# A change to a kernel

A Trainium2 kernel in Tile for eight cores. Each change is traced through the code before it is run; then its result is given, and at the end why.

## The inputs

From the reference program:

~~~python
D_MODEL = 1024
BATCH = 1
SEQ = 1024
DEPTH = 1
D_MIX = D_MODEL
D_A = D_MIX // 2
D_B = D_MIX - D_A
HEAD_DIM = 64
N_GROUPS_A = D_A // HEAD_DIM
N_GROUPS_B = D_B // HEAD_DIM
K_SHORT = 3
K_CONFORMER = 31
K_FFN = 3
D_FF = 2816
D_IN = 3 * D_A + 2 * D_B
RMS_EPS = 1e-6
LN_EPS = 1e-5
kernel_name = "hybrid_shortconv_conformer_convffn_block"
_drawn_inputs = setup_float32
def setup_float32(seed: int = 0) -> dict:
    key = jax.random.key(0)
    ks = jax.random.split(key, 16)
    f32 = jnp.float32
    def nrm(k, shape, scale):
        return jax.random.normal(k, shape, f32) * scale
    return {
        "x": jax.random.normal(ks[0], (BATCH, SEQ, D_MODEL), f32),
        "norm_mix_g": 1.0 + nrm(ks[1], (DEPTH, D_MODEL), 0.05),
        "w_in": nrm(ks[2], (DEPTH, D_MODEL, D_IN), D_MODEL ** -0.5),
        "conv_a_w": nrm(ks[3], (DEPTH, K_SHORT, D_A), K_SHORT ** -0.5),
        "conv_b_w": nrm(ks[4], (DEPTH, K_CONFORMER, D_B), K_CONFORMER ** -0.5),
        "conv_b_b": nrm(ks[5], (DEPTH, D_B), 0.02),
        "ln_b_g": 1.0 + nrm(ks[6], (DEPTH, D_B), 0.05),
        "ln_b_b": nrm(ks[7], (DEPTH, D_B), 0.02),
        "w_out": nrm(ks[8], (DEPTH, D_MIX, D_MODEL), D_MIX ** -0.5),
        "norm_ffn_g": 1.0 + nrm(ks[9], (DEPTH, D_MODEL), 0.05),
        "w_gate": nrm(ks[10], (DEPTH, D_MODEL, D_FF), D_MODEL ** -0.5),
        "w_up": nrm(ks[11], (DEPTH, D_MODEL, D_FF), D_MODEL ** -0.5),
        "conv_ffn_w": nrm(ks[12], (DEPTH, K_FFN, D_FF), K_FFN ** -0.5),
        "w_down": nrm(ks[13], (DEPTH, D_FF, D_MODEL), D_FF ** -0.5),
        "norm_final_g": 1.0 + nrm(ks[14], (D_MODEL,), 0.05),
    }
def setup_float32(seed=0):
    import zlib
    import numpy as np
    out = dict(_drawn_inputs(seed))
    spreads = {}
    factors = {'conv_b_b': 4.19, 'ln_b_b': 7.642}
    for name, (base, spread) in spreads.items():
        noise = np.random.default_rng([zlib.crc32(name.encode()), seed]).standard_normal(out[name].shape)
        drawn = base * np.exp(spread * noise) if base else spread * noise
        out[name] = __import__('jax').numpy.asarray(drawn.astype(out[name].dtype))
    for name, factor in factors.items():
        out[name] = (out[name] * factor).astype(out[name].dtype)
    return out
def setup_inputs():
    return {k: jnp.asarray(v).astype(jnp.bfloat16) for k, v in setup_float32(0).items()}
~~~

## The kernel

This version passes the check below.

~~~python
import concourse.bass as bass
from concourse import mybir
from concourse.libnrt import (
    TRN2_NUM_CORES_PER_NODE as NODE,
    PhysicalAddress,
    get_dma_mask_from_physical,
    logical_to_physical_core_id,
)
from concourse.kernels.custom_comms.operand import DstId, remote_transfer
BF = mybir.dt.bfloat16
F32 = mybir.dt.float32
ACT = mybir.ActivationFunctionType
ALU = mybir.AluOpType
S, D, DFF = 1024, 1024, 2816
HALO = 16
NT = 288
XP = 96
NB = 130
NF = 11
KD = D // 128
DQ = D // 4
def input_shard_spec():
    return {
        "conv_a_w": (None, None, "hbm"),
        "conv_b_w": (None, None, "hbm"),
        "conv_b_b": (None, "hbm"),
        "w_gate": (None, None, "hbm"),
        "w_up": (None, None, "hbm"),
        "conv_ffn_w": (None, None, "hbm"),
        "w_down": (None, "hbm", None),
    }
def _phys(arm, r):
    lg = arm.logical - arm.logical % 8 + r
    return logical_to_physical_core_id(lg, arm.node_id_4 & 1, trn_type="TRN2")
def _split_engines(src, dsts, per):
    taken, masks = 0, []
    for d in dsts:
        free = get_dma_mask_from_physical(src, d) & ~taken
        mine = [e for e in range(16) if free >> e & 1][:per]
        assert len(mine) == per
        m = sum(1 << e for e in mine)
        taken |= m
        masks.append(m)
    return masks
def kernel(tc, ins, outs):
    nc = tc.nc
    out = outs[0]
    PE, V, A, G, SP = nc.tensor, nc.vector, nc.scalar, nc.gpsimd, nc.sync
    ET = mybir.EngineType
    I = {k: v for k, v in ins.items()}
    with (
        tc.tile_pool(name="cst", bufs=1) as cst,
        tc.tile_pool(name="wts", bufs=1) as wts,
        tc.tile_pool(name="act", bufs=1) as act,
        tc.tile_pool(name="wrk", bufs=3) as wrk,
        tc.tile_pool(name="wrk2", bufs=2) as wrk2,
        tc.psum_pool(name="psb", bufs=8) as psb,
        tc.manual_schedule(engines={ET.SP, ET.PE, ET.Pool}),
    ):
        def bank(shape, dt=F32):
            return psb.tile(shape, dt, name="bank", tag="bank")
        xt = [act.tile([XP, D], BF, name=f"xt{j}") for j in range(3)]
        xo = act.tile([65, 2, D], BF, name="xo")
        wi = {s: wts.tile([128, KD, 256], BF, name=f"wi{s}") for s in range(5)}
        wo = wts.tile([128, 8, D], BF, name="wo")
        FC = [(0, 2), (2, 4), (4, 6), (6, 8), (8, 11)]
        wg = [wts.tile([128, KD, (b - a) * 128], BF, name=f"wg{a}") for a, b in FC]
        wu = [wts.tile([128, KD, (b - a) * 128], BF, name=f"wu{a}") for a, b in FC]
        wd = [wts.tile([128, (b - a), D], BF, name=f"wd{a}") for a, b in FC]
        NVB = 49
        vrG = cst.tile([8, 128], BF, name="vrG")
        vrA = cst.tile([8, 128], BF, name="vrA")
        vrB = cst.tile([NVB, 128], BF, name="vrB")
        cw = cst.tile([32, 256], BF, name="cw")
        gfin = cst.tile([128, DQ], BF, name="gfin")
        mask = cst.tile([128, NB], F32, name="mask")
        zero_d = nc.inline_tensor(__import__("numpy").zeros((128, 1), dtype="float32"), name="zcol")
        A.preload_act_table_set("silu_and_others")
        wz = cst.tile([128, 512], BF, name="wz")
        V.memset(wz[:], 0.0)
        V.memset(xt[0][0:HALO, :], 0.0)
        idf = cst.tile([128, 128], F32, name="idf")
        G.memset(cw[:].bitcast(F32), 0.0)
        G.memset(idf[:], 1.0)
        G.affine_select(out=idf[:], in_=idf[:], pattern=[[-1, 128]], compare_op=ALU.is_equal,
                        fill=0.0, base=0, channel_multiplier=1)
        G.memset(xt[2][64:XP, :].bitcast(F32), 0.0)
        G.memset(xo[0:1, 0, :].bitcast(F32), 0.0)
        G.memset(xo[64:65, 1, :].bitcast(F32), 0.0)
        idb = cst.tile([128, 128], BF, name="idb")
        V.tensor_copy(idb[:], idf[:])
        onf = cst.tile([128, 128], F32, name="onf")
        V.memset(onf[:], 1.0)
        onb = cst.tile([128, 128], BF, name="onb")
        V.memset(onb[:], 1.0)
        onl = cst.tile([128, 128], BF, name="onl")
        V.memset(onl[:], 1.0 / 512)
        nhalf = cst.tile([128, 4], F32, name="nhalf")
        V.memset(nhalf[:], -0.5)
        epl = cst.tile([1, 65], F32, name="epl")
        V.memset(epl[:], 512 * 1e-5)
        V.memset(mask[:], 1.0)
        w_in = I["w_in"][0].rearrange("(k p) (s h c) -> s h p k c", p=128, s=5, h=2)
        w_out = I["w_out"][0].rearrange("(b j p) d -> b p j d", b=4, p=128)
        x = I["x"][0]
        SEG_H, SEG_BG, SEG_CG, SEG_V, SEG_G = range(5)
        for arm in tc.SwitchCoreId([ET.SP], n=NODE):
            r = arm.logical % 8
            base = 256 * (r // 2) - HALO
            for j in (1, 0, 2):
                lo, hi = base + XP * j, base + XP * (j + 1)
                a, b = max(lo, 0), min(hi, S)
                SP.dma_start(out=xt[j][a - lo:b - lo, :], in_=x[a:b, :])
        def rows(vec):
            return vec.rearrange("(o n) -> o n", n=128)
        def rows2(mat):
            return mat.rearrange("t (o n) -> (t o) n", n=128)
        A.dma_start(out=vrG[:], in_=rows(I["norm_mix_g"][0]))
        A.dma_start(out=cw[0:31, :], in_=I["conv_b_w"][0])
        A.dma_start(out=vrA[0:6, :], in_=rows2(I["conv_a_w"][0]))
        A.dma_start(out=vrA[6:8, :], in_=rows(I["conv_b_b"][0]))
        for arm in tc.SwitchCoreId([ET.SP], n=NODE):
            r = arm.logical % 8
            q, h = r // 2, r % 2
            for s in (SEG_G, SEG_V, SEG_H, SEG_CG, SEG_BG):
                SP.dma_start(out=wi[s][:], in_=w_in[s, h])
            b0 = 256 * q + 128 * h - 1
            for a in range(2):
                lo = b0 + 65 * a
                c, d = max(lo, 0), min(lo + 65, S)
                SP.dma_start(out=xo[c - lo:d - lo, a, :], in_=x[c:d, :])
            if r == 0:
                SP.dma_start(out=mask[:, 0:1], in_=zero_d[:])
            if r == 7:
                SP.dma_start(out=mask[:, NB - 1:NB], in_=zero_d[:])
        offB = {"gf": 0, "lg": 8, "lb": 12, "cf0": 16, "cf1": 16 + NF, "cf2": 16 + 2 * NF}
        SP.dma_start(out=vrB[8:12, :], in_=rows(I["ln_b_g"][0]))
        SP.dma_start(out=vrB[12:16, :], in_=rows(I["ln_b_b"][0]))
        SP.dma_start(out=vrB[0:8, :], in_=rows(I["norm_ffn_g"][0]))
        SP.dma_start(out=vrB[16:49, :], in_=rows2(I["conv_ffn_w"][0]))
        for b in (2, 3, 0, 1):
            SP.dma_start(out=wo[:, 2 * b:2 * b + 2, :], in_=w_out[b])
        wgs = I["w_gate"][0].rearrange("(k p) c -> p k c", p=128)
        wus = I["w_up"][0].rearrange("(k p) c -> p k c", p=128)
        wds = I["w_down"][0].rearrange("(f p) d -> p f d", p=128)
        LD = []
        for c, (a, b) in enumerate(FC):
            LD.append(SP.dma_start(out=wg[c][:], in_=wgs[:, :, a * 128:b * 128]))
            LD.append(SP.dma_start(out=wu[c][:], in_=wus[:, :, a * 128:b * 128]))
        for c, (a, b) in enumerate(FC):
            LD.append(SP.dma_start(out=wd[c][:], in_=wds[:, a:b, :]))
        def after(later, earlier, why):
            tc.add_manual_dep(later.ins, earlier.ins.name,
                              mybir.DependencyInfo(mybir.DependencyClass.Sync, mybir.DependencyReason.DATA),
                              reason=why)
        for n in range(5, len(LD)):
            after(LD[n], LD[n - 3], "short DMA queue")
        for s in range(4):
            SP.dma_start(out=gfin[32 * s:32 * s + 32, :],
                         in_=I["norm_final_g"][DQ * s:DQ * s + DQ].partition_broadcast(32))
        CV = act.tile([128, 4, NB], BF, name="CV")
        YA = act.tile([128, 4, NB], BF, name="YA")
        HP = act.tile([128, KD, NB], BF, name="HP")
        DR = act.tile([128, 2, 512], BF, name="DR")
        res = act.tile([128, 4, 8, DQ], BF, name="res")
        with tc.collective(replica_groups=[list(range(8))],
                           shared_outs=[CV[:], YA[:], HP[:], DR[:], res[:]], sems=9) as cc:
            s_cv, s_ya, s_h, s_d0, s_d1, *s_f = cc.sems
            pz = bank([128, 512])
            for _ in range(7):
                PE.matmul(pz[:], wz[:, 0:128], wz[:], start=True, stop=True, skip_group_check=True)
            def columns(src, n, name):
                pv = bank([128, n], BF)
                PE.transpose(pv[:], src[:], idb[:n, :n])
                v = cst.tile([128, n], F32, name=name)
                V.tensor_copy(v[:], pv[:])
                return v
            xT = act.tile([128, KD, NT], BF, name="xT")
            ssq = act.tile([XP, 3], F32, name="ssq")
            junk = act.tile([128, D], BF, name="junk")
            pw = bank([128, 8, 8])
            for n, j in enumerate((1, 0, 2)):
                pt = bank([128, KD, XP], BF)
                for k in range(KD):
                    PE.transpose(pt[:, k, :], xt[j][:, k * 128:(k + 1) * 128], idb[:XP, :XP])
                if n == 0:
                    vG = columns(vrG, 8, "vG")
                for k in range(0, KD, 4):
                    V.tensor_tensor(xT[:, k:k + 4, XP * j:XP * (j + 1)], pt[:, k:k + 4, :],
                                    vG[:, k:k + 4].unsqueeze(2).to_broadcast([128, 4, XP]), ALU.mult)
                A.activation(junk[:XP, :], xt[j][:], ACT.Square, accum_out=ssq[:, j:j + 1])
                if n == 1:
                    for g in range(8):
                        for s in range(4):
                            PE.matmul(pw[32 * s:32 * s + 32, g, :], cw[:, 32 * g:32 * g + 32],
                                      idb[0:32, s:s + 29:4], start=True, stop=True,
                                      tile_position=(0, 32 * s), skip_group_check=True)
            vA = columns(vrA, 8, "vA")
            ms = act.tile([XP, 3], F32, name="ms")
            V.tensor_scalar(ms[:], ssq[:], 1.0 / D, 1e-6, ALU.mult, ALU.add)
            rs = act.tile([XP, 3], F32, name="rs")
            G.tensor_tensor(rs[:], ms[:], nhalf[:XP, :3], ALU.pow)
            m32 = cst.tile([128, 32], F32, name="m32")
            V.tensor_reduce(m32[:], idf[:].rearrange("p (j c) -> p c j", c=32), mybir.AxisListType.X, ALU.add)
            wst = cst.tile([128, 64], F32, name="wst")
            A.copy(wst[:], pw[:].rearrange("p g k -> p (g k)"))
            W4 = cst.tile([128, 64, 32], BF, name="W4")
            for i in range(2):
                G.tensor_tensor(W4[:, 32 * i:32 * i + 32, :],
                                wst[:, 32 * i:32 * i + 32].unsqueeze(2).to_broadcast([128, 32, 32]),
                                m32[:].unsqueeze(1).to_broadcast([128, 32, 32]), ALU.mult)
            def proj(seg, i, lo=0, hi=NT, mid=None):
                p = bank([128, NT])
                for k in range(KD):
                    PE.matmul(p[:, lo:hi], wi[seg][:, k, 128 * i:128 * (i + 1)], xT[:, k, lo:hi],
                              start=(k == 0), stop=(k == KD - 1))
                    if mid and k == 3:
                        mid()
                return p
            NW = 286
            u4 = act.tile([128, 8, NW], BF, name="u4")
            Yt = act.tile([128, 4, 258], BF, name="Yt")
            R = act.tile([128, NT], F32, name="R")
            R2 = act.tile([128, NT], F32, name="R2")
            U = []
            def gated(i):
                pg = proj(SEG_G, i)
                if i == 0:
                    pr = bank([128, NT])
                    for j in range(3):
                        dg = wrk.tile([XP, XP], F32, name="dg")
                        V.tensor_scalar_mul(dg[:], idf[:XP, :XP], rs[:, j:j + 1])
                        PE.matmul(pr[:, XP * j:XP * (j + 1)], onf[:XP, :], dg[:], start=True, stop=True)
                    V.tensor_copy(R[:], pr[:])
                    G.tensor_tensor(R2[:], R[:], R[:], ALU.mult)
                gt = wrk2.tile([128, NT], BF, name="gt")
                V.tensor_tensor(gt[:], pg[:], R[:], ALU.mult)
                th = wrk2.tile([128, NT], BF, name="th")
                A.activation(th[:], gt[:], ACT.Tanh, scale=0.5)
                pv_ = proj(SEG_V, i)
                vr = wrk2.tile([128, NT], BF, name="vr")
                V.scalar_tensor_tensor(vr[:], pv_[:], 0.5, R[:], ALU.mult, ALU.mult)
                u = act.tile([128, NT + 4], BF, name=f"u{i}")
                G.memset(u[:, NT:], 0.0)
                V.scalar_tensor_tensor(u[:, :NT], th[:], 1.0, vr[:], ALU.add, ALU.mult)
                U.append(u)
            def replicate(i):
                for g in range(4):
                    pu = bank([128, NW])
                    for s in range(4):
                        PE.matmul(pu[32 * s:32 * s + 32, :], idb[:, 32 * g:32 * g + 32], U[i][:, s:s + NW],
                                  start=True, stop=True, tile_position=(0, 32 * s), skip_group_check=True)
                    if g % 2 == 0:
                        A.copy(u4[:, 4 * i + g, :], pu[:])
                    else:
                        V.tensor_copy(u4[:, 4 * i + g, :], pu[:])
            def conv_b(i):
                pc = bank([128, 258])
                for k in range(8):
                    for g in range(4):
                        PE.matmul(pc[32 * g:32 * g + 32, :], W4[:, (4 * i + g) * 8 + k, :],
                                  u4[:, 4 * i + g, 4 * k:4 * k + 258], start=(k == 0), stop=(k == 7),
                                  tile_position=(0, 32 * g), skip_group_check=True)
                A.activation(Yt[:, 2 + i, :], pc[:], ACT.Identity, bias=vA[:, 6 + i:7 + i])
            def pair_send(idx, dst, sem):
                for arm in tc.SwitchCoreId([ET.Pool], n=NODE):
                    r = arm.logical % 8
                    h = r % 2
                    me, pa = _phys(arm, r), _phys(arm, r ^ 1)
                    masks = _split_engines(me, [me, me, pa, pa], 4)
                    tr = []
                    for t, (m, d) in enumerate(zip(masks, (me, me, pa, pa))):
                        a = PhysicalAddress.from_phys(d)
                        blk = h if t < 2 else 1 - h
                        j = t % 2
                        tr.append(remote_transfer(
                            dst_ids=[DstId(rid=a.rid, pnc=a.pnc)], dma_engine_mask=m, remote_sem=sem.sem,
                            src=Yt[:, idx + j, 128 * blk:128 * blk + NB],
                            dst=dst[:, 2 * h + j, :]))
                    cc.remote_dma_fused(tr)
                cc.wait_inc(sem, 16, acquire=[dst[:]])
            C4 = [None, None]
            HH = [None, None]
            def a_h(i):
                ph = proj(SEG_H, i, 14, 274)
                hh = wrk2.tile([128, 260], F32, name="hh")
                V.tensor_tensor(hh[:], ph[:, 14:274], R2[:, 14:274], ALU.mult)
                HH[i] = hh
            def a_cg(i, mid=None):
                pc = proj(SEG_CG, i, 14, 274, mid)
                ch = wrk2.tile([128, 260], BF, name="ch")
                V.tensor_tensor(ch[:], pc[:, 14:274], HH[i][:], ALU.mult)
                c1 = wrk2.tile([128, 258], F32, name="c1", tag="cx")
                A.activation(c1[:], ch[:, 0:258], ACT.Copy, scale=vA[:, 0 + i:1 + i])
                c2 = wrk2.tile([128, 258], F32, name="c2", tag="cy")
                V.scalar_tensor_tensor(c2[:], ch[:, 1:259], vA[:, 2 + i:3 + i], c1[:], ALU.mult, ALU.add)
                c3 = wrk2.tile([128, 258], F32, name="c3", tag="cx")
                V.scalar_tensor_tensor(c3[:], ch[:, 2:260], vA[:, 4 + i:5 + i], c2[:], ALU.mult, ALU.add)
                c4 = wrk2.tile([128, 258], F32, name="c4")
                G.tensor_tensor(c4[:], c3[:], R[:, 15:273], ALU.mult)
                C4[i] = c4
            def a_bg(i):
                pb = proj(SEG_BG, i, 15, 273)
                V.tensor_tensor(Yt[:, i, :], pb[:, 15:273], C4[i][:], ALU.mult)
            def col_sums(pc, m, src, ch, extra=None):
                for a in range(2):
                    for j in range(ch):
                        PE.matmul(pc[:, m, a:a + 1], src[:, j, 65 * a:65 * a + 65], onb[:, 0:1],
                                  start=(j == 0), stop=(j == ch - 1 and not extra), skip_group_check=True)
                    if extra:
                        PE.matmul(pc[:, m, a:a + 1], extra[:], onf[0:1, 0:1], start=False, stop=True,
                                  skip_group_check=True)
            def to_all(rc, nm):
                pb = bank([128, NB])
                for a in range(2):
                    dg = act.tile([65, 65], F32, name=f"dg_{nm}{a}")
                    V.tensor_scalar_mul(dg[:], idf[:65, :65], rc[:, a:a + 1])
                    PE.matmul(pb[:, 65 * a:65 * a + 65], onf[:65, :], dg[:], start=True, stop=True)
                return pb
            gated(0)
            gated(1)
            replicate(0)
            a_h(0)
            replicate(1)
            conv_b(0)
            conv_b(1)
            pair_send(2, CV, s_cv)
            a_cg(0)
            a_h(1)
            sq = act.tile([128, 4, NB], BF, name="sq")
            sqi = A.activation(sq[:], CV[:], ACT.Square)
            after(LD[0], sqi, "exchange first")
            pcl = bank([65, 2, 2])
            pst = bank([128, NB])
            rcl = act.tile([65, 2], F32, name="rcl")
            cen = act.tile([128, 4, NB], BF, name="cen")
            def ln_stats():
                col_sums(pcl, 0, CV, 4)
                col_sums(pcl, 1, sq, 4, epl)
                for j in range(4):
                    PE.matmul(pst[:], onl[:], CV[:, j, :], start=(j == 0), stop=(j == 3), skip_group_check=True)
                m2 = act.tile([65, 2], F32, name="m2")
                A.activation(m2[:], pcl[:, 0, :], ACT.Square, scale=1.0 / 512)
                ve = act.tile([65, 2], F32, name="ve")
                V.scalar_tensor_tensor(ve[:], pcl[:, 1, :], 1.0 / 512, m2[:], ALU.mult, ALU.subtract)
                vx = act.tile([65, 2], F32, name="vx")
                V.tensor_scalar_max(vx[:], ve[:], 1e-5)
                G.tensor_tensor(rcl[:], vx[:], nhalf[:65, 0:2], ALU.pow)
                mu = act.tile([128, NB], F32, name="mu")
                A.copy(mu[:], pst[:])
                V.tensor_tensor(cen[:], CV[:], mu[:].unsqueeze(1).to_broadcast([128, 4, NB]), ALU.subtract)
            a_cg(1, ln_stats)
            a_bg(0)
            a_bg(1)
            pair_send(0, YA, s_ya)
            got = act.tile([1, 1], BF, name="got")
            after(LD[2], G.tensor_copy(got[:], YA[0:1, 0, 0:1]), "exchange first")
            vB = columns(vrB, NVB, "vB")
            def colB(name, i):
                return vB[:, offB[name] + i:offB[name] + i + 1]
            lr = to_all(rcl, "ln")
            DT = [(0, 3), (3, 6), (6, 8)]
            XM = [bank([128, b - a, NB]) for a, b in DT]
            def xm(dt):
                return XM[dt // 3][:, dt % 3, :]
            for dt in range(8):
                for a in range(2):
                    PE.matmul(xm(dt)[:, 65 * a:65 * a + 65], xo[:, a, dt * 128:(dt + 1) * 128], idb[:65, :65],
                              start=(dt % 3 == 0 and a == 0), stop=False, skip_group_check=True)
            nrm = act.tile([128, 4, NB], BF, name="nrm")
            YB = act.tile([128, 4, NB], BF, name="YB")
            for j in range(0, 4, 2):
                V.tensor_tensor(nrm[:, j:j + 2, :], cen[:, j:j + 2, :],
                                lr[:].unsqueeze(1).to_broadcast([128, 2, NB]), ALU.mult)
            for j in range(4):
                A.activation(YB[:, j, :], nrm[:, j, :], ACT.Silu, bias=colB("lb", j), scale=colB("lg", j))
                for dt in range(8):
                    PE.matmul(xm(dt), wo[:, 4 + j, dt * 128:(dt + 1) * 128], YB[:, j, :], start=False, stop=False,
                              skip_group_check=True)
            hT = act.tile([128, KD, NB], BF, name="hT")
            hs = act.tile([128, KD, NB], BF, name="hs")
            xr = act.tile([128, KD, NB], BF, name="xr")
            for b, (a, e) in enumerate(DT):
                for j in range(4):
                    for dt in range(a, e):
                        PE.matmul(xm(dt), wo[:, j, dt * 128:(dt + 1) * 128], YA[:, j, :], start=False,
                                  stop=(j == 3), skip_group_check=True)
                V.tensor_tensor(hT[:, a:e, :], XM[b][:],
                                vB[:, a:e].unsqueeze(2).to_broadcast([128, e - a, NB]), ALU.mult)
                A.activation(hs[:, a:e, :], XM[b][:], ACT.Square)
            for b, (a, e) in enumerate(DT):
                A.copy(xr[:, a:e, :], XM[b][:])
            ST = [act.tile([128, NF, 128], BF, name=f"st{b}") for b in range(2)]
            RF = act.tile([128, NB], F32, name="RF")
            def chunk(f):
                c = min(f // 2, 4)
                return c, (f - FC[c][0]) * 128
            def unit_mm(blk, f):
                H = hT if blk == 0 else HP
                c, fo = chunk(f)
                p = bank([128, NB + 128])
                for k in range(KD):
                    PE.matmul(p[:, :NB], wg[c][:, k, fo:fo + 128], H[:, k, :], start=(k == 0), stop=(k == KD - 1),
                              skip_group_check=True)
                for k in range(KD):
                    PE.matmul(p[:, NB:], wu[c][:, k, fo:fo + 128], H[:, k, 1:129], start=(k == 0),
                              stop=(k == KD - 1), skip_group_check=True)
                return p
            def unit_el(blk, f, p):
                if blk == 0:
                    gs = wrk.tile([128, NB], BF, name="gs")
                    V.tensor_tensor(gs[:], p[:, :NB], RF[:], ALU.mult)
                else:
                    gs = p
                t1 = wrk.tile([128, 128], F32, name="t1")
                A.activation(t1[:], gs[:, 1:129], ACT.Copy, scale=colB("cf1", f))
                t2 = wrk.tile([128, 128], F32, name="t2")
                V.scalar_tensor_tensor(t2[:], gs[:, 0:128], colB("cf0", f), t1[:], ALU.mult, ALU.add)
                t3 = wrk.tile([128, 128], F32, name="t3")
                V.scalar_tensor_tensor(t3[:], gs[:, 2:130], colB("cf2", f), t2[:], ALU.mult, ALU.add)
                si = wrk.tile([128, 128], BF, name="si")
                A.activation(si[:], t3[:], ACT.Silu)
                if blk == 0:
                    sr = wrk.tile([128, 128], BF, name="sr")
                    G.tensor_tensor(sr[:], si[:], RF[:, 1:129], ALU.mult)
                    si = sr
                V.tensor_tensor(ST[blk][:, f, :], p[:, NB:], si[:], ALU.mult)
            pend = [unit_mm(0, 0), unit_mm(0, 1)]
            pcf = bank([65, 1, 2])
            col_sums(pcf, 0, hs, KD)
            vf = act.tile([65, 2], F32, name="vf")
            V.tensor_scalar(vf[:], pcf[:, 0, :], 1.0 / D, 1e-6, ALU.mult, ALU.add)
            rcf = act.tile([65, 2], F32, name="rcf")
            G.tensor_tensor(rcf[:], vf[:], nhalf[:65, 0:2], ALU.pow)
            pend += [unit_mm(0, 2), unit_mm(0, 3)]
            rf = to_all(rcf, "ffn")
            V.tensor_tensor(RF[:], rf[:], mask[:], ALU.mult)
            hN = act.tile([128, KD, NB], BF, name="hN")
            for k in range(0, KD, 4):
                G.tensor_tensor(hN[:, k:k + 4, :], hT[:, k:k + 4, :],
                                RF[:].unsqueeze(1).to_broadcast([128, 4, NB]), ALU.mult)
            def partner_send(dst, src, sem):
                for arm in tc.SwitchCoreId([ET.Pool], n=NODE):
                    r = arm.logical % 8
                    me, pp = _phys(arm, r), _phys(arm, r ^ 1)
                    a = PhysicalAddress.from_phys(pp)
                    (m,) = _split_engines(me, [pp], 16)
                    cc.remote_dma(dst, src, remote_sem=sem, pid=a.pnc, routing_id=a.rid, dma_engine_mask=m)
                cc.wait_inc(sem, 16, acquire=[dst])
            partner_send(HP[:], hN[:], s_h)
            for f in range(NF):
                unit_el(0, f, pend[f])
                if f + 4 < NF:
                    pend.append(unit_mm(0, f + 4))
            for f in range(NF):
                unit_el(1, f, unit_mm(1, f))
            dp = act.tile([128, 2, 512], BF, name="dp")
            for half, sem in ((0, s_d0), (1, s_d1)):
                p = bank([128, 512])
                for f in range(NF):
                    c, fo = chunk(f)
                    PE.matmul(p[:], ST[1][:, f, :], wd[c][:, fo // 128, 512 * half:512 * half + 512],
                              start=(f == 0), stop=(f == NF - 1), skip_group_check=True)
                A.copy(dp[:, half, 0:256], p[:, 0:256])
                V.tensor_copy(dp[:, half, 256:512], p[:, 256:512])
                partner_send(DR[:, half, :], dp[:, half, :], sem)
            Qm = cst.tile([128, 4, 32], F32, name="Qm")
            V.tensor_copy(Qm[:], m32[:].unsqueeze(1).to_broadcast([128, 4, 32]))
            fin = act.tile([128, 4, DQ], BF, name="fin")
            fs = act.tile([128, 4], F32, name="fs")
            E = [bank([128, DQ]) for _ in range(4)]
            drf = DR[:].rearrange("p a b -> p (a b)")
            def own(p, fa, fb):
                t0 = 32 * p
                if fa == 0:
                    for j in range(2):
                        for s in range(4):
                            PE.matmul(E[p][32 * s:32 * s + 32, 128 * j:128 * j + 128],
                                      xr[:, 2 * s + j, 1 + t0:33 + t0], idb[:], start=(j == 0), stop=False,
                                      tile_position=(0, 32 * s), skip_group_check=True)
                for f in range(fa, fb):
                    c, fo = chunk(f)
                    for s in range(4):
                        PE.matmul(E[p][32 * s:32 * s + 32, :], ST[0][:, f, t0:t0 + 32],
                                  wd[c][:, fo // 128, DQ * s:DQ * s + DQ], start=False, stop=False,
                                  tile_position=(0, 32 * s), skip_group_check=True)
            def received(p):
                for s in range(4):
                    PE.matmul(E[p][32 * s:32 * s + 32, :], idb[:, 32 * p:32 * p + 32], drf[:, DQ * s:DQ * s + DQ],
                              start=False, stop=True, tile_position=(0, 32 * s), skip_group_check=True)
                jk = wrk2.tile([128, DQ], BF, name="jk")
                A.activation(jk[:], E[p][:], ACT.Square, accum_out=fs[:, p:p + 1])
            def finish(p):
                pq = bank([128, 1])
                PE.matmul(pq[:], Qm[:].rearrange("p a b -> p (a b)"), fs[:, p:p + 1], start=True, stop=True)
                fe = wrk2.tile([128, 1], F32, name="fe")
                V.tensor_scalar(fe[:], pq[:], 1.0 / D, 1e-6, ALU.mult, ALU.add)
                fr = wrk2.tile([128, 1], F32, name="fr")
                G.tensor_tensor(fr[:], fe[:], nhalf[:, 0:1], ALU.pow)
                V.scalar_tensor_tensor(fin[:, p, :], E[p][:], fr[:], gfin[:], ALU.mult, ALU.mult)
                for arm in tc.SwitchCoreId([ET.Pool], n=NODE):
                    r = arm.logical % 8
                    me, zz = _phys(arm, r), _phys(arm, 0)
                    a = PhysicalAddress.from_phys(zz)
                    m = get_dma_mask_from_physical(me, zz)
                    cc.remote_dma(res[:, p, r, :], fin[:, p, :], remote_sem=s_f[p], pid=a.pnc,
                                  routing_id=a.rid, dma_engine_mask=m)
                    if r == 0:
                        n = sum(bin(get_dma_mask_from_physical(_phys(arm, i), zz)).count("1") for i in range(8))
                        cc.wait_inc(s_f[p], n, acquire=[res[:, p]])
                ov = out[0].rearrange("(r v t) (s c) -> v s t r c", v=4, t=32, c=DQ)
                for arm in tc.SwitchCoreId([ET.SP], n=NODE):
                    if arm.logical % 8 == 0:
                        for s in range(4):
                            SP.dma_start(out=ov[p, s], in_=res[32 * s:32 * s + 32, p])
            own(0, 0, NF)
            own(1, 0, 4)
            received(0)
            own(1, 4, NF)
            received(1)
            finish(0)
            own(2, 0, NF)
            received(2)
            finish(1)
            own(3, 0, NF)
            received(3)
            finish(2)
            finish(3)
~~~

## The check

Each version is built for the chip and then run in the instruction-level simulator with its race detector on. The run must end, and the outputs must be finite and agree with the reference within bounds. A version can fail by a data race, a semaphore race, a deadlock, NaN or inf, wrong values, a read of memory that it has not written, or a refusal by the build. The simulator fills memory that was never written with NaN and refuses most reads of bytes that still belong to an earlier tile. Tile gives a tile its slot at its first write; tiles of one tag take their slots in the order in which the code first writes them, while other ready work may be reordered; a deadlock over slots is found when the kernel is built. The race detector takes semaphore waits and drains, with what follows from them, as order. Queue order serves between TensorE's matmuls and transposes, except in the row-tile case below; on another engine it does not order a compute instruction's write after an earlier compute instruction's read, whatever the distance. It also counts as data races, when nothing orders them, two engines on one PSUM bank and 32-partition quadrant, reads included; two matmuls from different row tiles of one tiling mode into one bank and quadrant; and two Pool instructions in which different Q7 cores both read or both write the same 16 partitions, the cores being counted from each operand's start partition. A wait on an engine's compute instruction covers its earlier compute instructions. Most reads of SBUF or PSUM bytes last written under another tensor's name are refused, padding included.

## Change 1, to the kernel above

~~~diff
--- before.py
+++ after.py
@@ -19,6 +19,7 @@
 NF = 11
 KD = D // 128
 DQ = D // 4
+NS = 6
 def input_shard_spec():
     return {
         "conv_a_w": (None, None, "hbm"),
@@ -57,6 +58,8 @@
         tc.psum_pool(name="psb", bufs=8) as psb,
         tc.manual_schedule(engines={ET.SP, ET.PE, ET.Pool}),
     ):
+        front = tc.manual_schedule(engines={ET.DVE, ET.Activation})
+        front.__enter__()
         def bank(shape, dt=F32):
             return psb.tile(shape, dt, name="bank", tag="bank")
         xt = [act.tile([XP, D], BF, name=f"xt{j}") for j in range(3)]
@@ -100,6 +103,10 @@
         epl = cst.tile([1, 65], F32, name="epl")
         V.memset(epl[:], 512 * 1e-5)
         V.memset(mask[:], 1.0)
+        eps = cst.tile([128, 1], F32, name="eps")
+        V.memset(eps[:], 1e-6)
+        m32 = cst.tile([128, 32], F32, name="m32")
+        V.tensor_reduce(m32[:], idf[:].rearrange("p (j c) -> p c j", c=32), mybir.AxisListType.X, ALU.add)
         w_in = I["w_in"][0].rearrange("(k p) (s h c) -> s h p k c", p=128, s=5, h=2)
         w_out = I["w_out"][0].rearrange("(b j p) d -> b p j d", b=4, p=128)
         x = I["x"][0]
@@ -138,26 +145,27 @@
         SP.dma_start(out=vrB[12:16, :], in_=rows(I["ln_b_b"][0]))
         SP.dma_start(out=vrB[0:8, :], in_=rows(I["norm_ffn_g"][0]))
         SP.dma_start(out=vrB[16:49, :], in_=rows2(I["conv_ffn_w"][0]))
-        for b in (2, 3, 0, 1):
-            SP.dma_start(out=wo[:, 2 * b:2 * b + 2, :], in_=w_out[b])
         wgs = I["w_gate"][0].rearrange("(k p) c -> p k c", p=128)
         wus = I["w_up"][0].rearrange("(k p) c -> p k c", p=128)
         wds = I["w_down"][0].rearrange("(f p) d -> p f d", p=128)
         LD = []
+        for b in (2, 3, 0, 1):
+            LD.append(SP.dma_start(out=wo[:, 2 * b:2 * b + 2, :], in_=w_out[b]))
         for c, (a, b) in enumerate(FC):
             LD.append(SP.dma_start(out=wg[c][:], in_=wgs[:, :, a * 128:b * 128]))
             LD.append(SP.dma_start(out=wu[c][:], in_=wus[:, :, a * 128:b * 128]))
         for c, (a, b) in enumerate(FC):
             LD.append(SP.dma_start(out=wd[c][:], in_=wds[:, a:b, :]))
+        for s in range(4):
+            SP.dma_start(out=gfin[32 * s:32 * s + 32, :],
+                         in_=I["norm_final_g"][DQ * s:DQ * s + DQ].partition_broadcast(32))
         def after(later, earlier, why):
             tc.add_manual_dep(later.ins, earlier.ins.name,
                               mybir.DependencyInfo(mybir.DependencyClass.Sync, mybir.DependencyReason.DATA),
                               reason=why)
-        for n in range(5, len(LD)):
-            after(LD[n], LD[n - 3], "short DMA queue")
-        for s in range(4):
-            SP.dma_start(out=gfin[32 * s:32 * s + 32, :],
-                         in_=I["norm_final_g"][DQ * s:DQ * s + DQ].partition_broadcast(32))
+        mark = cst.tile([1, 4], F32, name="mark")
+        def loads_after_send(n, i):
+            after(LD[n], G.memset(mark[:, i:i + 1], 0.0), "the exchange goes first")
         CV = act.tile([128, 4, NB], BF, name="CV")
         YA = act.tile([128, 4, NB], BF, name="YA")
         HP = act.tile([128, KD, NB], BF, name="HP")
@@ -167,7 +175,7 @@
                            shared_outs=[CV[:], YA[:], HP[:], DR[:], res[:]], sems=9) as cc:
             s_cv, s_ya, s_h, s_d0, s_d1, *s_f = cc.sems
             pz = bank([128, 512])
-            for _ in range(7):
+            for _ in range(5):
                 PE.matmul(pz[:], wz[:, 0:128], wz[:], start=True, stop=True, skip_group_check=True)
             def columns(src, n, name):
                 pv = bank([128, n], BF)
@@ -178,13 +186,12 @@
             xT = act.tile([128, KD, NT], BF, name="xT")
             ssq = act.tile([XP, 3], F32, name="ssq")
             junk = act.tile([128, D], BF, name="junk")
+            vG = columns(vrG, 8, "vG")
             pw = bank([128, 8, 8])
             for n, j in enumerate((1, 0, 2)):
                 pt = bank([128, KD, XP], BF)
                 for k in range(KD):
                     PE.transpose(pt[:, k, :], xt[j][:, k * 128:(k + 1) * 128], idb[:XP, :XP])
-                if n == 0:
-                    vG = columns(vrG, 8, "vG")
                 for k in range(0, KD, 4):
                     V.tensor_tensor(xT[:, k:k + 4, XP * j:XP * (j + 1)], pt[:, k:k + 4, :],
                                     vG[:, k:k + 4].unsqueeze(2).to_broadcast([128, 4, XP]), ALU.mult)
@@ -195,20 +202,19 @@
                             PE.matmul(pw[32 * s:32 * s + 32, g, :], cw[:, 32 * g:32 * g + 32],
                                       idb[0:32, s:s + 29:4], start=True, stop=True,
                                       tile_position=(0, 32 * s), skip_group_check=True)
-            vA = columns(vrA, 8, "vA")
             ms = act.tile([XP, 3], F32, name="ms")
-            V.tensor_scalar(ms[:], ssq[:], 1.0 / D, 1e-6, ALU.mult, ALU.add)
+            G.tensor_scalar(ms[:], ssq[:], 1.0 / D, 1e-6, ALU.mult, ALU.add)
             rs = act.tile([XP, 3], F32, name="rs")
             G.tensor_tensor(rs[:], ms[:], nhalf[:XP, :3], ALU.pow)
-            m32 = cst.tile([128, 32], F32, name="m32")
-            V.tensor_reduce(m32[:], idf[:].rearrange("p (j c) -> p c j", c=32), mybir.AxisListType.X, ALU.add)
             wst = cst.tile([128, 64], F32, name="wst")
             A.copy(wst[:], pw[:].rearrange("p g k -> p (g k)"))
             W4 = cst.tile([128, 64, 32], BF, name="W4")
-            for i in range(2):
+            def taps(i):
                 G.tensor_tensor(W4[:, 32 * i:32 * i + 32, :],
                                 wst[:, 32 * i:32 * i + 32].unsqueeze(2).to_broadcast([128, 32, 32]),
                                 m32[:].unsqueeze(1).to_broadcast([128, 32, 32]), ALU.mult)
+            taps(0)
+            vA = columns(vrA, 8, "vA")
             def proj(seg, i, lo=0, hi=NT, mid=None):
                 p = bank([128, NT])
                 for k in range(KD):
@@ -222,28 +228,15 @@
             Yt = act.tile([128, 4, 258], BF, name="Yt")
             R = act.tile([128, NT], F32, name="R")
             R2 = act.tile([128, NT], F32, name="R2")
-            U = []
-            def gated(i):
-                pg = proj(SEG_G, i)
-                if i == 0:
-                    pr = bank([128, NT])
-                    for j in range(3):
-                        dg = wrk.tile([XP, XP], F32, name="dg")
-                        V.tensor_scalar_mul(dg[:], idf[:XP, :XP], rs[:, j:j + 1])
-                        PE.matmul(pr[:, XP * j:XP * (j + 1)], onf[:XP, :], dg[:], start=True, stop=True)
-                    V.tensor_copy(R[:], pr[:])
-                    G.tensor_tensor(R2[:], R[:], R[:], ALU.mult)
+            U = [act.tile([128, NT + 4], BF, name=f"u{i}") for i in range(2)]
+            def gated(i, pg, pv_):
                 gt = wrk2.tile([128, NT], BF, name="gt")
                 V.tensor_tensor(gt[:], pg[:], R[:], ALU.mult)
                 th = wrk2.tile([128, NT], BF, name="th")
                 A.activation(th[:], gt[:], ACT.Tanh, scale=0.5)
-                pv_ = proj(SEG_V, i)
                 vr = wrk2.tile([128, NT], BF, name="vr")
                 V.scalar_tensor_tensor(vr[:], pv_[:], 0.5, R[:], ALU.mult, ALU.mult)
-                u = act.tile([128, NT + 4], BF, name=f"u{i}")
-                G.memset(u[:, NT:], 0.0)
-                V.scalar_tensor_tensor(u[:, :NT], th[:], 1.0, vr[:], ALU.add, ALU.mult)
-                U.append(u)
+                V.scalar_tensor_tensor(U[i][:, :NT], th[:], 1.0, vr[:], ALU.add, ALU.mult)
             def replicate(i):
                 for g in range(4):
                     pu = bank([128, NW])
@@ -261,7 +254,8 @@
                         PE.matmul(pc[32 * g:32 * g + 32, :], W4[:, (4 * i + g) * 8 + k, :],
                                   u4[:, 4 * i + g, 4 * k:4 * k + 258], start=(k == 0), stop=(k == 7),
                                   tile_position=(0, 32 * g), skip_group_check=True)
-                A.activation(Yt[:, 2 + i, :], pc[:], ACT.Identity, bias=vA[:, 6 + i:7 + i])
+                A.activation(Yt[:, 2 + i, 0:129], pc[:, 0:129], ACT.Identity, bias=vA[:, 6 + i:7 + i])
+                V.tensor_scalar_add(Yt[:, 2 + i, 129:258], pc[:, 129:258], vA[:, 6 + i:7 + i])
             def pair_send(idx, dst, sem):
                 for arm in tc.SwitchCoreId([ET.Pool], n=NODE):
                     r = arm.logical % 8
@@ -279,29 +273,30 @@
                             dst=dst[:, 2 * h + j, :]))
                     cc.remote_dma_fused(tr)
                 cc.wait_inc(sem, 16, acquire=[dst[:]])
-            C4 = [None, None]
-            HH = [None, None]
-            def a_h(i):
-                ph = proj(SEG_H, i, 14, 274)
+            def a_h(ph):
                 hh = wrk2.tile([128, 260], F32, name="hh")
                 V.tensor_tensor(hh[:], ph[:, 14:274], R2[:, 14:274], ALU.mult)
-                HH[i] = hh
-            def a_cg(i, mid=None):
-                pc = proj(SEG_CG, i, 14, 274, mid)
+                return hh
+            def a_ch(i, pc, hh):
                 ch = wrk2.tile([128, 260], BF, name="ch")
-                V.tensor_tensor(ch[:], pc[:, 14:274], HH[i][:], ALU.mult)
-                c1 = wrk2.tile([128, 258], F32, name="c1", tag="cx")
+                V.tensor_tensor(ch[:], pc[:, 14:274], hh[:], ALU.mult)
+                c1 = wrk2.tile([128, 258], F32, name="c1")
                 A.activation(c1[:], ch[:, 0:258], ACT.Copy, scale=vA[:, 0 + i:1 + i])
-                c2 = wrk2.tile([128, 258], F32, name="c2", tag="cy")
+                return ch, c1
+            def a_c2(i, ch, c1):
+                c2 = wrk2.tile([128, 258], F32, name="c2")
                 V.scalar_tensor_tensor(c2[:], ch[:, 1:259], vA[:, 2 + i:3 + i], c1[:], ALU.mult, ALU.add)
-                c3 = wrk2.tile([128, 258], F32, name="c3", tag="cx")
+                return c2
+            def a_c3(i, ch, c2):
+                c3 = wrk2.tile([128, 258], F32, name="c3")
                 V.scalar_tensor_tensor(c3[:], ch[:, 2:260], vA[:, 4 + i:5 + i], c2[:], ALU.mult, ALU.add)
+                return c3
+            def a_c4(c3):
                 c4 = wrk2.tile([128, 258], F32, name="c4")
                 G.tensor_tensor(c4[:], c3[:], R[:, 15:273], ALU.mult)
-                C4[i] = c4
-            def a_bg(i):
-                pb = proj(SEG_BG, i, 15, 273)
-                V.tensor_tensor(Yt[:, i, :], pb[:, 15:273], C4[i][:], ALU.mult)
+                return c4
+            def a_y(i, pb, c4):
+                V.tensor_tensor(Yt[:, i, :], pb[:, 15:273], c4[:], ALU.mult)
             def col_sums(pc, m, src, ch, extra=None):
                 for a in range(2):
                     for j in range(ch):
@@ -310,26 +305,46 @@
                     if extra:
                         PE.matmul(pc[:, m, a:a + 1], extra[:], onf[0:1, 0:1], start=False, stop=True,
                                   skip_group_check=True)
-            def to_all(rc, nm):
+            def to_all(rc, nm, where=None):
                 pb = bank([128, NB])
+                dgs = []
                 for a in range(2):
                     dg = act.tile([65, 65], F32, name=f"dg_{nm}{a}")
                     V.tensor_scalar_mul(dg[:], idf[:65, :65], rc[:, a:a + 1])
-                    PE.matmul(pb[:, 65 * a:65 * a + 65], onf[:65, :], dg[:], start=True, stop=True)
-                return pb
-            gated(0)
-            gated(1)
+                    dgs.append(dg)
+                def mm():
+                    for a in range(2):
+                        PE.matmul(pb[:, 65 * a:65 * a + 65], onf[:65, :], dgs[a][:], start=True, stop=True)
+                return pb, mm
+            pg0 = proj(SEG_G, 0)
+            pv0 = proj(SEG_V, 0)
+            pr = bank([128, NT])
+            for j in range(3):
+                dg = wrk.tile([XP, XP], F32, name="dg")
+                V.tensor_scalar_mul(dg[:], idf[:XP, :XP], rs[:, j:j + 1])
+                PE.matmul(pr[:, XP * j:XP * (j + 1)], onf[:XP, :], dg[:], start=True, stop=True)
+            V.tensor_copy(R[:], pr[:])
+            for i in range(2):
+                G.memset(U[i][:, NT:], 0.0)
+            G.tensor_tensor(R2[:], R[:], R[:], ALU.mult)
+            gated(0, pg0, pv0)
+            pg1 = proj(SEG_G, 1)
+            pv1 = proj(SEG_V, 1)
+            gated(1, pg1, pv1)
+            taps(1)
             replicate(0)
-            a_h(0)
+            hh0 = a_h(proj(SEG_H, 0, 14, 274))
             replicate(1)
             conv_b(0)
             conv_b(1)
             pair_send(2, CV, s_cv)
-            a_cg(0)
-            a_h(1)
+            loads_after_send(3, 0)
+            ch0, c1_0 = a_ch(0, proj(SEG_CG, 0, 14, 274), hh0)
+            c2_0 = a_c2(0, ch0, c1_0)
             sq = act.tile([128, 4, NB], BF, name="sq")
-            sqi = A.activation(sq[:], CV[:], ACT.Square)
-            after(LD[0], sqi, "exchange first")
+            A.activation(sq[:], CV[:], ACT.Square)
+            hh1 = a_h(proj(SEG_H, 1, 14, 274))
+            c3_0 = a_c3(0, ch0, c2_0)
             pcl = bank([65, 2, 2])
             pst = bank([128, NB])
             rcl = act.tile([65, 2], F32, name="rcl")
@@ -341,24 +356,36 @@
                     PE.matmul(pst[:], onl[:], CV[:, j, :], start=(j == 0), stop=(j == 3), skip_group_check=True)
                 m2 = act.tile([65, 2], F32, name="m2")
                 A.activation(m2[:], pcl[:, 0, :], ACT.Square, scale=1.0 / 512)
+                mu = act.tile([128, NB], F32, name="mu")
+                A.copy(mu[:], pst[:])
                 ve = act.tile([65, 2], F32, name="ve")
                 V.scalar_tensor_tensor(ve[:], pcl[:, 1, :], 1.0 / 512, m2[:], ALU.mult, ALU.subtract)
                 vx = act.tile([65, 2], F32, name="vx")
                 V.tensor_scalar_max(vx[:], ve[:], 1e-5)
                 G.tensor_tensor(rcl[:], vx[:], nhalf[:65, 0:2], ALU.pow)
-                mu = act.tile([128, NB], F32, name="mu")
-                A.copy(mu[:], pst[:])
                 V.tensor_tensor(cen[:], CV[:], mu[:].unsqueeze(1).to_broadcast([128, 4, NB]), ALU.subtract)
-            a_cg(1, ln_stats)
-            a_bg(0)
-            a_bg(1)
+            pcg1 = proj(SEG_CG, 1, 14, 274, ln_stats)
+            c4_0 = a_c4(c3_0)
+            ch1, c1_1 = a_ch(1, pcg1, hh1)
+            pb0 = proj(SEG_BG, 0, 15, 273)
+            lr, lr_mm = to_all(rcl, "ln")
+            c2_1 = a_c2(1, ch1, c1_1)
+            pb1 = proj(SEG_BG, 1, 15, 273, lr_mm)
+            vB = columns(vrB, NVB, "vB")
+            nrm = act.tile([128, 4, NB], BF, name="nrm")
+            def normalize(j):
+                V.tensor_tensor(nrm[:, j:j + 2, :], cen[:, j:j + 2, :],
+                                lr[:].unsqueeze(1).to_broadcast([128, 2, NB]), ALU.mult)
+            normalize(0)
+            c3_1 = a_c3(1, ch1, c2_1)
+            c4_1 = a_c4(c3_1)
+            normalize(2)
+            a_y(0, pb0, c4_0)
+            a_y(1, pb1, c4_1)
             pair_send(0, YA, s_ya)
-            got = act.tile([1, 1], BF, name="got")
-            after(LD[2], G.tensor_copy(got[:], YA[0:1, 0, 0:1]), "exchange first")
-            vB = columns(vrB, NVB, "vB")
+            loads_after_send(6, 1)
             def colB(name, i):
                 return vB[:, offB[name] + i:offB[name] + i + 1]
-            lr = to_all(rcl, "ln")
             DT = [(0, 3), (3, 6), (6, 8)]
             XM = [bank([128, b - a, NB]) for a, b in DT]
             def xm(dt):
@@ -367,11 +394,7 @@
                 for a in range(2):
                     PE.matmul(xm(dt)[:, 65 * a:65 * a + 65], xo[:, a, dt * 128:(dt + 1) * 128], idb[:65, :65],
                               start=(dt % 3 == 0 and a == 0), stop=False, skip_group_check=True)
-            nrm = act.tile([128, 4, NB], BF, name="nrm")
             YB = act.tile([128, 4, NB], BF, name="YB")
-            for j in range(0, 4, 2):
-                V.tensor_tensor(nrm[:, j:j + 2, :], cen[:, j:j + 2, :],
-                                lr[:].unsqueeze(1).to_broadcast([128, 2, NB]), ALU.mult)
             for j in range(4):
                 A.activation(YB[:, j, :], nrm[:, j, :], ACT.Silu, bias=colB("lb", j), scale=colB("lg", j))
                 for dt in range(8):
@@ -425,6 +448,8 @@
                     G.tensor_tensor(sr[:], si[:], RF[:, 1:129], ALU.mult)
                     si = sr
                 V.tensor_tensor(ST[blk][:, f, :], p[:, NB:], si[:], ALU.mult)
+            UN = [(0, f) for f in range(NS)] + [(1, f) for f in range(NS)]
+            UN += [(0, f) for f in range(NS, NF)] + [(1, f) for f in range(NS, NF)]
             pend = [unit_mm(0, 0), unit_mm(0, 1)]
             pcf = bank([65, 1, 2])
             col_sums(pcf, 0, hs, KD)
@@ -433,12 +458,13 @@
             rcf = act.tile([65, 2], F32, name="rcf")
             G.tensor_tensor(rcf[:], vf[:], nhalf[:65, 0:2], ALU.pow)
             pend += [unit_mm(0, 2), unit_mm(0, 3)]
-            rf = to_all(rcf, "ffn")
+            rf, rf_mm = to_all(rcf, "ffn")
+            rf_mm()
             V.tensor_tensor(RF[:], rf[:], mask[:], ALU.mult)
             hN = act.tile([128, KD, NB], BF, name="hN")
-            for k in range(0, KD, 4):
-                G.tensor_tensor(hN[:, k:k + 4, :], hT[:, k:k + 4, :],
-                                RF[:].unsqueeze(1).to_broadcast([128, 4, NB]), ALU.mult)
+            V.tensor_tensor(hN[:, 4:8, :], hT[:, 4:8, :], RF[:].unsqueeze(1).to_broadcast([128, 4, NB]), ALU.mult)
+            G.tensor_tensor(hN[:, 0:4, :], hT[:, 0:4, :], RF[:].unsqueeze(1).to_broadcast([128, 4, NB]), ALU.mult)
+            front.__exit__(None, None, None)
             def partner_send(dst, src, sem):
                 for arm in tc.SwitchCoreId([ET.Pool], n=NODE):
                     r = arm.logical % 8
@@ -448,12 +474,15 @@
                     cc.remote_dma(dst, src, remote_sem=sem, pid=a.pnc, routing_id=a.rid, dma_engine_mask=m)
                 cc.wait_inc(sem, 16, acquire=[dst])
             partner_send(HP[:], hN[:], s_h)
-            for f in range(NF):
-                unit_el(0, f, pend[f])
-                if f + 4 < NF:
-                    pend.append(unit_mm(0, f + 4))
-            for f in range(NF):
-                unit_el(1, f, unit_mm(1, f))
+            loads_after_send(10, 2)
+            for n, (blk, f) in enumerate(UN):
+                if n >= 4:
+                    pend.append(unit_mm(blk, f))
+                if n >= 4:
+                    unit_el(*UN[n - 4], pend[n - 4])
+            for n in range(len(UN) - 4, len(UN)):
+                unit_el(*UN[n], pend[n])
+            A.preload_act_table_set("sqrt_and_others")
             dp = act.tile([128, 2, 512], BF, name="dp")
             for half, sem in ((0, s_d0), (1, s_d1)):
                 p = bank([128, 512])
@@ -494,9 +523,9 @@
                 pq = bank([128, 1])
                 PE.matmul(pq[:], Qm[:].rearrange("p a b -> p (a b)"), fs[:, p:p + 1], start=True, stop=True)
                 fe = wrk2.tile([128, 1], F32, name="fe")
-                V.tensor_scalar(fe[:], pq[:], 1.0 / D, 1e-6, ALU.mult, ALU.add)
+                A.activation(fe[:], pq[:], ACT.Sqrt, scale=1.0 / D, bias=eps[:])
                 fr = wrk2.tile([128, 1], F32, name="fr")
-                G.tensor_tensor(fr[:], fe[:], nhalf[:, 0:1], ALU.pow)
+                V.reciprocal(fr[:], fe[:])
                 V.scalar_tensor_tensor(fin[:, p, :], E[p][:], fr[:], gfin[:], ALU.mult, ALU.mult)
                 for arm in tc.SwitchCoreId([ET.Pool], n=NODE):
                     r = arm.logical % 8
@@ -511,18 +540,20 @@
                 ov = out[0].rearrange("(r v t) (s c) -> v s t r c", v=4, t=32, c=DQ)
                 for arm in tc.SwitchCoreId([ET.SP], n=NODE):
                     if arm.logical % 8 == 0:
-                        for s in range(4):
-                            SP.dma_start(out=ov[p, s], in_=res[32 * s:32 * s + 32, p])
+                        SP.dma_start(out=ov[p], in_=res[:, p].rearrange("(s t) r c -> s t r c", s=4))
             own(0, 0, NF)
             own(1, 0, 4)
             received(0)
-            own(1, 4, NF)
+            own(1, 4, 9)
+            finish(0)
+            own(1, 9, NF)
             received(1)
-            finish(0)
-            own(2, 0, NF)
+            own(2, 0, 5)
+            finish(1)
+            own(2, 5, NF)
             received(2)
-            finish(1)
-            own(3, 0, NF)
+            own(3, 0, 5)
+            finish(2)
+            own(3, 5, NF)
             received(3)
-            finish(2)
             finish(3)
~~~

### Trace

1. Hunks in order.
 - `NS = 6`, used only in the unit order `UN`.
 - `front`: a nested manual schedule for DVE and Activation, exited after `hN`.
 - `eps` is new; `m32` moves up to the constants.
 - SP: `wo` joins `LD` (LD[0..3]), wg/wu become LD[4..13], wd LD[14..18]; gfin moves; the queue-depth dependencies go; `mark` and `loads_after_send` arrive.
 - Five warm-up matmuls; `vG` earlier, `vA` later; `ms` on Pool; `taps(i)`.
 - `gated` takes its banks as arguments; `U` is created up front, with its pad memsets later.
 - `conv_b` output split between ACT and DVE.
 - Branch A split into stages; tags c1, c2, c3 replace cx, cy.
 - `to_all` returns a bank and a deferred matmul closure.
 - hN split between DVE and Pool; units interleaved, four ahead.
 - Final norm: Sqrt on ACT, then reciprocal on DVE; stores become one DMA per `p`; own/received/finish interleaved.

2. Are the new constants written first? `V.memset(eps[:], 1e-6)` precedes the Sqrt. `m32` reads `idf`, which Pool filled earlier; the Pool-to-DVE edge comes from the tile dependency. `mark` is only written, one column per call, and `[1, 4]` covers indices 0, 1, 2. The pad `U[i][:, NT:]` is memset before `replicate(i)` in code order, and `s + NW` reaches 289, inside 292.

3. Can SP's waits close a cycle? LD[3] (wo columns 2:4) waits on the Pool memset after the CV exchange. It is needed by the `wo[:, j]` matmuls with YA, later than that exchange. LD[6] (wg1) waits on the memset after the YA exchange; its first reader is `unit_mm(0, 2)`, after that. LD[10] (wg3, f = 6, 7) waits on the memset after the HP exchange. Before HP is sent only units (0,0) to (0,3) are multiplied, using wg0, wg1, wu0, wu1 = LD[4..7]. The HP send therefore needs nothing behind LD[10], and gfin behind them is read only in `finish`. The chain runs forward only.

4. DVE, ACT, Pool and PE in fixed order, first part. Pool: ms, rs, taps(0), two pads, R2, taps(1), send. ms needs the three Squares; taps(0) needs `wst` (ACT, from pw) and `m32`. DVE: vG, six xT multiplies, vA, three dg, R, gt0, vr0, u0, gt1, vr1, u1, then copies of replicate(0), hh0, copies of replicate(1). R2 on Pool needs R and precedes hh0; hh0 needs R2. PE issues pg0, pv0, pr, pg1, pv1, four pu, ph0, four pu in matching order. No instruction waits on a later one of its own queue.

5. Middle part. After `conv_b`, DVE runs ch0, c2_0, hh1, c3_0, ve, vx, cen, ch1, two dg, c2_1, vB, normalize(0), c3_1, normalize(2), y0, y1. Pool runs the rcl power, then c4_0, then c4_1, then the YA send. The two dg wait on rcl, whose inputs ve and vx stand earlier on DVE. c4_0 waits on c3_0, also earlier. `lr_mm` runs at k == 3 of pb1 on PE, before normalize(0) reads lr. ACT runs c1_0, sq, m2, mu, c1_1; sq waits only for CV. This closes without a cycle.

6. PSUM slots, counted by first write with eight buffers: pz 1, vG 2, pt 3, 4, pw 5, pt 6, vA 7, pg0 8, pv0 9, pr 10, pg1 11, pv1 12, pu 13–16, ph0 17, pu 18–21, pc 22, 23, pcg0 24, ph1 25, pcg1 26, pcl 27, pst 28, pb0 29, pb1 30, lr 31, vB 32, XM 33–35, units 36, 37, pcf 38, units 39, 40, rf 41, units 42, 43. At 35 the live ones are pb0, pb1, lr, vB and three XM at most, seven. Unit 42 can take an XM bank, freed by hT, hs, xr, all earlier in fixed order. At n = 6 unit 44 can take the bank of unit 0, whose `unit_el` was issued at n = 4. At most five units are live, so eight banks suffice.

7. Does `unit_mm(1, 0)` at n = 6 block PE against the exchange? It reads HP. The partner's send needs its hN, thus RF, rf and hs, none behind that matmul. `sr` on Pool sits behind the HP wait, so elements of block 0 finish later, but HP does not need them. Units 12 to 16 are (0,6) to (0,10) and 17 to 21 are (1,6) to (1,10); the last loop finishes 18 to 21. Every `ST[blk][:, f]` is written once.

8. `conv_b`: ACT reads `pc[:, 0:129]` and DVE reads `pc[:, 129:258]`, one bank on all quadrants. The Trainium skill's PSUM page says that this collides, even read against read. The two accesses belong to one Tile tensor, and Tile's bank tracker serializes two engines on one bank within a tensor, so an ordering is emitted. The send reads columns 0:130 or 128:258, both spanning the seam, and so depends on both writers. Column 129 starts at byte 258 of its row, a multiple of two, which is the bf16 SBUF alignment.

9. Final norm. `fe = sqrt(sum/1024 + 1e-6)`, then `fr = 1/fe`, equals the old power -0.5. pq is PSUM read by ACT, which is legal; Pool would not be. `finish(0)` between `own(1,4,9)` and `own(1,9,NF)` writes pq, a different live tile from E[1], so the running sum's bits stand. Each `finish(p)` comes after `received(p)`. From E0 on only E0, E1, pq0, E2, pq1, E3, pq2, pq3 are taken: eight. A Silu scheduled near the preload still gets its table, since the ScalarE page says a load is placed before each activation that needs one.

10. The store. Old: four DMAs of `res[32*s:32*s+32, p]`. New: `res[:, p].rearrange("(s t) r c -> s t r c", s=4)` into `ov[p]`. Shapes agree: [4, 32, 8, 256] both sides; row index (r v t), column (s c), as before. Does dim 1 of the source, t, step whole partitions? As printed, yes: s steps 32 rows, t one row. The DMA page warns that a non-leading partition step mis-addresses, with `(k p) f -> p k f` as the example. Here the order is not permuted: s = 0, t = 31 is partition 31 and s = 1, t = 0 is partition 32, so s and t are one uniform walk of 128 partitions with one row step. Collapsed to [row, 128] and [1, 2048], it meets the dim-0 rule, while the DRAM side keeps four dims. The lines that do or do not collapse it are not printed. If it is left split, t = 31 would be 31 × 16 KiB into the partition, out of bounds. This stays open, leaning to the collapsed reading, whose bytes are right and acquired by `wait_inc(s_f[p], n, acquire=[res[:, p]])`.

11. Space: c1 and c3 no longer share, about 2 KiB more per partition, with small constants; the growth is small.

12. Weighing. The orders, banks and semaphores all close forward. The riskiest new access is the single store from `res`. It is closed by `"(s t) r c -> s t r c"` keeping the partition order uniform, though only if that walk collapses to dim 0. The next risk, the split read of `pc`, is ordered by Tile. The forecast is a pass, with real doubt on the store's addressing.

Verdict before the run: it passes the check (chance of passing: 57 in 100).

### Result

The version was refused by the build.

~~~text
ValueError: Not enough space for pool "wrk2" with 15.875 kb per partition, max_allocated=0 in MemoryType.SB. There was 14.53125 kb per partition left
Pool allocated at kernel.py:68
~~~

## Trying a fix

The build finds no room for pool "wrk2". Its two slots per tag hold, padded to 32 bytes, gt, th and vr at 576, hh at 1056, ch at 544, c1, c2, c3 and c4 at 1056 each, jk at 512, fe and fr at 32. That is 8128 bytes, twice 16256: the message's 15.875 kb. The 14.53125 kb left is 14880 bytes, so 1376 are missing. The change gave c1 and c3 tags of their own in place of "cx", adding 2112 bytes. A repair must free at least 1376. Sharing "cx" again gives 14144 bytes and suits the staged order c1_0, c3_0, c1_1, c3_1: c1_1 reuses the slot read by c2_0, and c3_1 the slot read by c4_0, both earlier. "cy" had a single user, so c2 costs nothing new.

~~~diff
--- before.py
+++ after.py
@@ -281,5 +281,5 @@
                 ch = wrk2.tile([128, 260], BF, name="ch")
                 V.tensor_tensor(ch[:], pc[:, 14:274], hh[:], ALU.mult)
-                c1 = wrk2.tile([128, 258], F32, name="c1")
+                c1 = wrk2.tile([128, 258], F32, name="c1", tag="cx")
                 A.activation(c1[:], ch[:, 0:258], ACT.Copy, scale=vA[:, 0 + i:1 + i])
                 return ch, c1
@@ -289,5 +289,5 @@
                 return c2
             def a_c3(i, ch, c2):
-                c3 = wrk2.tile([128, 258], F32, name="c3")
+                c3 = wrk2.tile([128, 258], F32, name="c3", tag="cx")
                 V.scalar_tensor_tensor(c3[:], ch[:, 2:260], vA[:, 4 + i:5 + i], c2[:], ALU.mult, ALU.add)
                 return c3
~~~

The pool falls to 13.8125 kb against 14.53125 kb, leaving 736 bytes. The shared tag adds waits only on c2_0 and c4_0, which stand earlier on DVE and Pool, so no slot cycle arises. What the space refusal may have hidden is the single store from `res`, whose DRAM side keeps four dimensions and whose SBUF side splits the partitions; a refusal or misaddressing there is the main doubt. Chance of passing: 60 in 100.

The patched version was refused by the build.

~~~text
ValueError: Unable to balance aps with more than 3 dims for APs out and res_1525 with shapes [4, 32, 8, 256] and [4, 32, 8, 256]; aps [[256, 4], [1024, 32], [131072, 8], [1, 256]] and [[262144, 4], [8192, 32], [256, 8], [1, 256]]
Generated at kernel.py:543
ant_traceback:   File "test.py", line 546, in test_kernel
_ret = kernel(tc, ins, outs)
File "kernel.py", line 548, in kernel
finish(0)
File "kernel.py", line 543, in finish
SP.dma_start(out=ov[p], in_=res[:, p].rearrange("(s t) r c -> s t r c", s=4))
I-3642:  SP DMACopy wait:S[DMAHW2_88]>=80 wait:S[DMAHOSTGEN0_88]>=16 wait:S[collective_5_88]>=96 out=[sym_ap(out)] in=[sym_ap(res_1525)] queue=qSPDynamicHW mode=Copy oob_is_err=True cce_op=AluOpType.bypass single_packet=False ant_dge_precooked=False  update:S[DMAHW2_88]+=16 layer=timed_kernel
~~~

### A second try, on top of the first

The run shows that the space fault is gone: the build now reaches `finish(0)`, and a fault hidden before shows. The one store per p is refused as having more than 3 dims. In the message the first pattern is `ov[p]`: s steps 256 over 4, t 1024 over 32, r 131072 over 8, c 1 over 256. No neighbouring pair merges, since 32 times 1024 is 32768, not 256, and 8 times 131072 is not 1024. The second is `res`, where r and c merge; even step 10's collapse would not help the DRAM side. A repair needs at most three dims per DMA. The message's line is the fault, so fixing s outside, four stores as before, leaves t, r, c. All finish calls share it.

~~~diff
--- before.py
+++ after.py
@@ -541,5 +541,6 @@
                 for arm in tc.SwitchCoreId([ET.SP], n=NODE):
                     if arm.logical % 8 == 0:
-                        SP.dma_start(out=ov[p], in_=res[:, p].rearrange("(s t) r c -> s t r c", s=4))
+                        for s in range(4):
+                            SP.dma_start(out=ov[p, s], in_=res[32 * s:32 * s + 32, p])
             own(0, 0, NF)
             own(1, 0, 4)
~~~

Each store now has three dims, [32, 8, 256] on both sides, the form that the passing kernel built with, over the same bytes and behind the same acquire. It adds no tile. What remains untested is all that comes after the build: the split read of `pc`, the interleaved units and the Sqrt ending. Their orders close forward on paper, so a pass is more likely than not. Chance of passing: 77 in 100.

The patched version passed the check.

The run confirms that both refusals are gone and that the rest of the change passes the check; the patched version was not run on a chip. The patch cures both faults. It gives up separate slots for `c1` and `c3`, so c1_1 waits for c2_0 and c3_1 for c4_0, and takes back the single store per `p`. All four `finish` calls share the mended line. No hunk is proven alone.

## Why change 1 failed

Tiles without a `tag` are keyed by name, and a tag takes `bufs` slots of its largest tile. The shared "cx" had kept `wrk2` within what the other pools leave.

The second rule: a DMA whose two patterns cannot be brought to at most three dimensions is refused by the build. Fixing `s` outside the DMA had kept each store at three; joining the four brought in the fourth.

On a chip. The build refuses this version, so no program exists and nothing reaches a chip.

The trace in hindsight. Step 11 met the first fault and dismissed it: "c1 and c3 no longer share, about 2 KiB more per partition ... the growth is small". Nothing was compared with the room left, and step 12 left space out of its weighing. Adding the printed tiles gives `cst` 10816, `wts` 104448, `act` 74528, `wrk` 8160: 197952 bytes. Against the Trainium skill's SBUF figure of about 208 KiB, 15040 remain, 160 above the message's figure and still too little.

Step 10 wrote that "the DRAM side keeps four dims" and passed on. It doubted the right store, but for its partition walk. The second refusal is over the number of dimensions; whether the chip would have addressed the split walk rightly is not settled, and the patched version no longer has it.

Step 7 says `sr` "sits behind the HP wait", and step 3 places the `mark` memsets after the exchange. `cc.wait_inc` by default executes nothing and holds no engine; the memsets follow the send in Pool's order, not its arrival.

To carry over. When a change removes a shared `tag`, multiply the padded tile that gains slots of its own by the pool's `bufs` and add up every SBUF pool before calling the growth small. When it joins several DMAs into one, merge the neighbouring dimensions of both sides and count what is left.
